# A change to a kernel

A Trainium2 kernel in Tile for eight cores. Each change is traced through the code before it is run; then its result is given, and at the end why.

## The inputs

From the reference program:

~~~python
D_MODEL = 1024
BATCH = 1
SEQ = 256
DEPTH = 1
GRID_W = 64
D_MIX = D_MODEL
D_CONV = D_MIX // 2
D_ATTN = D_MIX - D_CONV
HEAD_DIM = 64
N_HEADS = D_ATTN // HEAD_DIM
CONV_WIDTH = 31
NA_ROWS = 8
NA_COLS = 16
D_FF = -(-8 * D_MODEL // (3 * 256)) * 256
D_IN = 2 * D_CONV + 3 * D_ATTN
EPS = 1e-6
DEPTH_2 = 2
CHUNK = 64
ATTN_WIDTH = D_MODEL // 2
ATTN_HEADS = ATTN_WIDTH // HEAD_DIM
ROPE_DIM = HEAD_DIM // 4
ROPE_THETA = 500000.0
IDX_HEADS = 4
IDX_DIM = 64
IDX_SCALE = (IDX_DIM ** -0.5) * (IDX_HEADS ** -0.5)
TOPK_MAX = 256
QBLOCK = 64
CONV_WIDTH_2 = D_MODEL // 2
CONV_GROUPS = 8
CONV_K = 3
N_BRANCH = 2
MLP_HIDDEN = 4 * D_MODEL
PROJ_SIZES = (ATTN_WIDTH, ATTN_WIDTH, ATTN_WIDTH, IDX_HEADS * IDX_DIM, IDX_DIM, IDX_HEADS,
              CONV_WIDTH_2, CONV_WIDTH_2, CONV_WIDTH_2, N_BRANCH * D_MODEL)
IN_COLS = sum(PROJ_SIZES)
_drawn_inputs = setup_float32
def setup_float32(seed=0):
    out = dict(first_inputs(seed))
    for name, value in second_inputs(seed + 1).items():
        if name != "x":
            out[name + "_2"] = value
    return out
def setup_float32(seed=0):
    import zlib
    import numpy as np
    out = dict(_drawn_inputs(seed))
    spreads = {}
    factors = {'q_norm_g': 5.871,
     'k_norm_g': 7.095,
     'conv_ln_g': 2.86,
     'conv_ln_b': 3.057,
     'norm_final_2': 23.686,
     'rpb': 7.03,
     'norm2_g': 4.217,
     'norm_mix_2': 3.178,
     'norm_mlp_2': 9.408}
    for name, (base, spread) in spreads.items():
        noise = np.random.default_rng([zlib.crc32(name.encode()), seed]).standard_normal(out[name].shape)
        drawn = base * np.exp(spread * noise) if base else spread * noise
        out[name] = __import__('jax').numpy.asarray(drawn.astype(out[name].dtype))
    for name, factor in factors.items():
        out[name] = (out[name] * factor).astype(out[name].dtype)
    return out
def setup_inputs():
    return {k: jnp.asarray(v).astype(jnp.bfloat16) for k, v in setup_float32(0).items()}
~~~

## The kernel

This version passes the check below. Parts that the changes do not touch are left out, as marked.

~~~python
import numpy as np
import ml_dtypes
from concourse import mybir
import concourse.bass as bass
BF = mybir.dt.bfloat16
HF = mybir.dt.float16
F32 = mybir.dt.float32
ACT = mybir.ActivationFunctionType
ALU = mybir.AluOpType
AX = mybir.AxisListType
ENG = mybir.EngineType
G = [list(range(8))]
R8 = ("core_a", "core_b", "hbm")
EPS = 1e-6
NEG = -1e30
DEPTH = 3
def input_shard_spec():
    return {
        "rpb": (None, R8, None, None),
        "dw_kernel": (None, None, R8),
        "dw_bias": (None, R8),
        "conv_w_2": (None, None, R8),
        "w_gate": (None, None, R8),
        "w_up": (None, None, R8),
        "w_down": (None, R8, None),
        "w_mlp_up_2": (None, None, R8),
        "w_mlp_down_2": (None, R8, None),
    }
def _consts():
    bf = ml_dtypes.bfloat16
    ident = np.eye(128, dtype=np.float32)
# ... lines 32 to 38 left out
    rep = np.zeros((128, 128), np.float32)
    for p in range(128):
        rep[p % 32, p] = 1.0
    perm = np.zeros((128, 16), np.float32)
# ... lines 43 to 64 left out
    return c1, c2, cf, adm.astype(bf), ocs
def kernel(tc, ins, outs):
    with tc.manual_schedule(engines={ENG.PE, ENG.Activation, ENG.DVE, ENG.SP}):
        _body(tc, ins, outs)
def _body(tc, ins, outs):
# ... lines 70 to 73 left out
    with tc.sbuf_pool(name="wp", bufs=1) as wp, tc.sbuf_pool(name="ap", bufs=1) as sp, \
            tc.psum_pool(name="ps", bufs=1) as pp:
        def T(name, shape, dt=F32, pool=sp, tag=None, bufs=1):
            return pool.tile(list(shape), dt, name=name, tag=tag or name, bufs=bufs)
        def bank(dt=F32):
            return pp.tile([128, 512 if dt == F32 else 1024], dt, name="bank", tag="bank", bufs=7)
        def xchg(pairs, kind):
            with tc.collective(replica_groups=G, shared_outs=[d for d, _ in pairs], sems=len(pairs)) as cc:
                incs = []
                for s, (dst, src) in zip(cc.sems, pairs):
                    kw = {"repeat": "R p f -> S p R f"} if kind == "ag" else {"rearrange": "R p S f -> S p R f"}
                    if kind == "mix":
                        kw = {"rearrange": "R p S f -> S p R f"} if len(src.shape) == 3 else {"repeat": "R p f -> S p R f"}
                    incs.append(cc.remote_dma_broadcast_einops(dst, src, remote_sem=s, **kw))
                for s, inc, (dst, _) in zip(cc.sems, incs, pairs):
                    cc.wait_inc(s, inc, acquire=[dst])
        mm = nc.tensor.matmul
        V_, A_, P_ = nc.vector, nc.scalar, nc.gpsimd
        wdmas = []
        def wload(out, in_):
            d = nc.sync.dma_start(out=out, in_=in_)
            if len(wdmas) >= DEPTH:
                tc.add_manual_dep(d.ins, wdmas[-DEPTH].ins.name, mybir.DependencyInfo(mybir.DependencyClass.Sync, mybir.DependencyReason.DATA), reason="throttle")
            wdmas.append(d)
# ... lines 98 to 100 left out
        dbank = pp.tile([128, 512], F32, name="dbank", tag="dbank", bufs=1)
        def warm(n):
            for _ in range(n):
                mm(dbank[:], lhsT=dum[:, 0:128], rhs=dum[:], start=True, stop=True)
# ... lines 105 to 108 left out
        A_.dma_start(out=c1[:], in_=nc.inline_tensor(c1_np, name="c1c")[:])
        A_.dma_start(out=vtA[:], in_=ins["norm1_g"][0].rearrange("(k p) -> k p", p=128))
        nc.sync.dma_start(out=xt[:, 1, :], in_=ins["x"][0, 128:256, :])
        ident, rev, ones = c1[:, 0:128], c1[:, 128:256], c1[:, 256:384]
# ... lines 113 to 121 left out
        P_.dma_start(out=vtB[0:31, :], in_=ins["dw_kernel"][0])
        P_.dma_start(out=vtB[31:32, :], in_=ins["dw_bias"][:, :])
        P_.dma_start(out=vtB[32:33, :], in_=ins["q_norm_g"][:, :])
        P_.dma_start(out=vtB[33:34, :], in_=ins["k_norm_g"][:, :])
# ... lines 126 to 142 left out
        mask01, negm, rep, perm = c2[:, 0:256], c2[:, 256:512], c2[0:32, 512:640], c2[0:16, 640:656]
# ... lines 144 to 154 left out
        oC, oS = ocs[:, 0:32], ocs[:, 32:64]
# ... lines 156 to 169 left out
        LD = {}
        def load_in(l):
            wv = ins["w_in_2"][l].rearrange("(k p) c -> p k c", p=128)
            wiq = T(f"wiq{l}", [128, 8, 324], BF, wp)
# ... lines 174 to 182 left out
            LD["in", l] = (wa, wiq, wgt)
        def load_w8(nm, key, l):
            w = T(f"{key}{l}", [128, 4, 1024], BF, wp, "w8", 6)
            v = ins[nm][l].rearrange("(k p) c -> p k c", p=128)
            for j in range(4):
                wload(w[:, j, :], v[:, j, :])
            LD[key, l] = w
        def load_up(l):
            w = T(f"up{l}", [128, 8, 512], BF, wp, "w8", 6)
            v = ins["w_mlp_up_2"][l].rearrange("(k p) c -> p k c", p=128)
            for j in range(4):
                wload(w[:, 2 * j:2 * j + 2, :], v[:, 2 * j:2 * j + 2, :])
            LD["up", l] = w
        def load_m(l):
            w = T(f"wm{l}", [128, 8, 1024], BF, wp, "w16", 2)
            v = ins["w_mix_out_2"][l].rearrange("(k p) c -> p k c", p=128)
            for j in range(8):
                wload(w[:, j, :], v[:, j, :])
            LD["m", l] = w
# ... lines 202 to 209 left out
        mhalf = T("mhalf", [128, 4])
# ... lines 211 to 213 left out
        uus = []
# ... lines 215 to 230 left out
        for t in range(2):
            b0, b1 = bank(BF), bank(BF)
            xb.append((b0, b1))
            for k in range(8):
                nc.tensor.transpose((b0 if k < 4 else b1)[:, 128 * (k % 4):128 * (k % 4) + 128], xt[:, t, 128 * k:128 * k + 128], ident)
        def xev(t, j):
            V_.tensor_tensor(h1[:, 4 * j:4 * j + 4, 128 * t:128 * t + 128], xb[t][j][:, 0:512].rearrange("p (k t) -> p k t", t=128), g1[:, 4 * j:4 * j + 4].unsqueeze(2).to_broadcast([128, 4, 128]), ALU.mult)
        xev(0, 0)
# ... lines 239 to 249 left out
        VB = T("VB", [64, 34])
# ... lines 251 to 265 left out
        for t in range(2):
            A_.activation(th[:, t, :], pz[t][:, 64:128], ACT.Tanh, scale=rx[:, 2 + t:3 + t])
            V_.tensor_scalar(as_[:, t, :], pz[t][:, 0:64], rx[:, t:t + 1], None, ALU.mult)
        for t in range(2):
            V_.scalar_tensor_tensor(u[:, t, :], th[:, t, :], 1.0, as_[:, t, :], ALU.add, ALU.mult)
        for t in range(2):
            for k in range(8):
# ... lines 273 to 288 left out
        V_.reduce_sum(s4[:], sq1[:], axis=AX.X)
        V_.tensor_scalar(s4[:], s4[:], 1.0 / 64, EPS, ALU.mult, ALU.add)
        r4 = T("r4", [128, 4])
        P_.tensor_tensor(r4[:], s4[:], mhalf[:], ALU.pow)
        gqk = T("gqk", [64, 1])
        V_.tensor_scalar(gqk[:], VB[:, 32:33], VB[:, 33:34], 0.125, ALU.mult, ALU.mult)
        for t in range(2):
            V_.tensor_scalar(vb[:, t, :], pzq[t][:, 128:192], rx[:, t:t + 1], None, ALU.mult)
        bias = T("bias", [128, 2, 256], BF)
        V_.tensor_tensor(bias[:], raw[:].rearrange("p t a b -> p t (a b)"), mask01.unsqueeze(1).to_broadcast([128, 2, 256]), ALU.mult)
        qn = T("qn", [128, 4, 64], HF)
        V_.tensor_tensor(qn[:], z4, r4[:].unsqueeze(2).to_broadcast([128, 4, 64]), ALU.mult)
        V_.tensor_tensor(bias[:], bias[:], negm.unsqueeze(1).to_broadcast([128, 2, 256]), ALU.add)
        yc = T("yc", [64, 8, 32], HF)
        A_.activation(yc[:].rearrange("p s t -> p (s t)"), pc[0:64, 0:256], ACT.Identity, bias=dwb, scale=0.5)
        convr = T("convr", [64, 8, 32], HF)
        xchg([(convr[:], yc[:])], "a2a")
        bq = [bank(HF), bank(HF)]
        for t in range(2):
# ... lines 308 to 310 left out
        kT = T("kT", [64, 256], HF)
        V_.tensor_scalar(qT[:], bq[0][0:64, 0:256], gqk[:], None, ALU.mult)
        A_.copy(kT[:], bq[1][0:64, 0:256])
        X = T("X0", [128, 8, 32], F32, sp, "X", 2)
        VC = T("VC", [128, 64])
        VD = T("VD", [128, 64])
        dcw = T("dcw", [128, 6, 64], BF)
        lnv = T("lnv", [64, 16])
        bx = bank(BF)
        for k in range(8):
            nc.tensor.transpose(bx[:, 32 * k:32 * k + 32], xo[:, 128 * k:128 * k + 128], ident[0:32, 0:32])
        nc.tensor.transpose(bx[:, 256:384], vtC[:], ident)
        nc.tensor.transpose(bx[:, 384:512], vtD[:], ident)
        pS = [bank(), bank()]
        for t in range(2):
            mm(pS[t][:, 0:256], lhsT=rev, rhs=bias[:, t, :], start=True, stop=False)
            mm(pS[t][:, 0:256], lhsT=qT[:, 128 * t:128 * t + 128], rhs=kT[:], start=False, stop=True)
        def softmax(pS, n, mid):
            nm = T(f"nm{n}", [128, 2], F32, sp, "nm")
            P = T(f"P{n}", [128, 2, 256], HF, sp, "P")
            sm = T(f"sm{n}", [128, 2], F32, sp, "sm")
            dg = T(f"dg{n}", [128, 2, 128], HF, sp, "dg")
            PT = T(f"PT{n}", [128, 2, 256], HF, sp, "PT")
            for t in range(2):
                V_.tensor_reduce(nm[:, t:t + 1], pS[t][:, 0:256], AX.X, ALU.max, negate=True)
                A_.activation(P[:, t, :], pS[t][:, 0:256], ACT.Exp, bias=nm[:, t:t + 1], accum_out=sm[:, t:t + 1])
            mid()
            for t in range(2):
                V_.reciprocal(sm[:, t:t + 1], sm[:, t:t + 1])
                V_.tensor_scalar(dg[:, t, :], identh, sm[:, t:t + 1], None, ALU.mult)
            b = [bank(), bank()]
            for t in range(2):
                for kt in range(2):
                    mm(b[kt][:, 128 * t:128 * t + 128], lhsT=P[:, t, 128 * kt:128 * kt + 128], rhs=dg[:, t, :], start=True, stop=True)
            V_.tensor_copy(PT[:, 0, :], b[0][:, 0:256])
            A_.copy(PT[:, 1, :], b[1][:, 0:256])
            return PT
        y2 = T("y2", [64, 8, 32], F32, sp, "k0")
        mv = T("mv", [32, 4])
        d2 = T("d2", [32, 2, 32])
        pl = bank()
        def mid1():
            V_.tensor_copy(VC[:, 0:56], bx[:, 256:312])
            V_.tensor_copy(VD[:, 0:56], bx[:, 384:440])
            A_.activation(y2[:], convr[:], ACT.Square)
            for r in range(8):
                mm(pl[0:32, 0:1], lhsT=convr[:, r, :], rhs=ones[0:64, 0:1], start=(r == 0), stop=(r == 7))
            for r in range(8):
                mm(pl[0:32, 1:2], lhsT=y2[:, r, :], rhs=onesf[0:64, 0:1], start=(r == 0), stop=(r == 7))
        PT = softmax(pS, "a", mid1)
        g2 = VC[:, 8:16]
        gmix = [VC[:, 16:24], VC[:, 24:32]]
        gmlp = [VC[:, 32:40], VC[:, 40:48]]
        gfin = VC[:, 48:56]
        V_.tensor_scalar(mv[:, 0:2], pl[0:32, 0:2], 1.0 / 512, None, ALU.mult)
        V_.scalar_tensor_tensor(mv[:, 2:3], mv[:, 0:1], mv[:, 0:1], mv[:, 1:2], ALU.mult, ALU.subtract)
        V_.tensor_scalar(mv[:, 2:3], mv[:, 2:3], -1.0, EPS, ALU.mult, ALU.add)
        P_.tensor_tensor(mv[:, 3:4], mv[:, 2:3], mhalf[0:32, 0:1], ALU.pow)
        po = bank()
        for kt in range(2):
            mm(po[64:128, 0:256], lhsT=vb[:, kt, :], rhs=PT[:, kt, :], start=(kt == 0), stop=(kt == 1))
        oT = T("oT", [128, 8, 32], HF)
        A_.copy(oT[64:128].rearrange("p s t -> p (s t)"), po[64:128, 0:256])
        mixr = T("mixr", [128, 8, 32], HF)
        xchg([(mixr[64:128], oT[64:128])], "a2a")
        V_.tensor_scalar(lnv[:], VD[0:64, 0:16], 0.5, None, ALU.mult)
        V_.tensor_scalar(d2[:, 0, :], id32f, mv[:, 0:1], None, ALU.mult)
        V_.tensor_scalar(d2[:, 1, :], id32f, mv[:, 3:4], None, ALU.mult)
        pb = bank()
        mm(pb[0:64, 0:64], lhsT=onesf[0:32, :], rhs=d2[:], start=True, stop=True)
        yn = T("yn", [64, 8, 32], F32, sp, "k1")
        b832 = lambda a: a.unsqueeze(1).to_broadcast([64, 8, 32])
        v832 = lambda a: a.unsqueeze(2).to_broadcast([64, 8, 32])
        V_.tensor_tensor(yn[:], convr[:], b832(pb[0:64, 0:32]), ALU.subtract)
        V_.tensor_tensor(yn[:], yn[:], b832(pb[0:64, 32:64]), ALU.mult)
        V_.tensor_tensor(yn[:], yn[:], v832(lnv[:, 0:8]), ALU.mult)
        V_.tensor_tensor(yn[:], yn[:], v832(lnv[:, 8:16]), ALU.add)
        th2 = T("th2", [64, 8, 32])
        A_.activation(th2[:], yn[:], ACT.Tanh)
        A_.preload_act_table_set("sqrt_and_others")
        V_.scalar_tensor_tensor(mixr[0:64], th2[:], 1.0, yn[:], ALU.add, ALU.mult)
        V_.tensor_copy(X[:], bx[:, 0:256].rearrange("p (k t) -> p k t", t=32))
        for j in range(6):
            V_.tensor_scalar(dcw[64:128, j, :], ident[64:128, 64:128], VD[64:128, 50 + j:51 + j], None, ALU.mult)
        warm(4)
        H = lambda a: slice(4 * a, 4 * a + 4)
        v3 = lambda b: b[:, 0:128].rearrange("p (m t) -> p m t", t=32)
        class Norm:
            def __init__(self, g, n):
                self.g, self.n = g, n
                self.sq = T(f"sq{n}", [128, 8, 32], BF, sp, "sq")
                self.xg = T(f"xg{n}", [128, 8, 32], F32, sp, "xg")
                self.b = bank()
            def half(self, X, a):
                A_.activation(self.sq[:, H(a), :], X[:, H(a), :], ACT.Square)
                P_.tensor_tensor(self.xg[:, H(a), :], X[:, H(a), :], self.g[:, H(a)].unsqueeze(2).to_broadcast([128, 4, 32]), ALU.mult)
                for k in range(4 * a, 4 * a + 4):
                    mm(self.b[:, 0:32], lhsT=ones, rhs=self.sq[:, k, :], start=(k == 0), stop=(k == 7))
            def finish(self):
                r = T(f"r{self.n}", [128, 32], F32, sp, "r")
                A_.activation(r[:], self.b[:, 0:32], ACT.Sqrt, bias=eps[:], scale=1.0 / 1024)
                V_.reciprocal(r[:], r[:])
                h = T(f"h{self.n}", [128, 8, 32], HF, sp, "h", 2)
                for a in range(2):
                    V_.tensor_tensor(h[:, H(a), :], self.xg[:, H(a), :], r[:].unsqueeze(1).to_broadcast([128, 4, 32]), ALU.mult)
                return h
        def gather(h, n, extra=()):
            hT = T(f"hT{n}", [128, 8, 8, 32], HF, sp, "big4", 5)
            xchg([(hT[:, :, H(a), :].rearrange("p r m t -> p r (m t)"), h[:, H(a), :].rearrange("p m t -> p (m t)")) for a in range(2)] + list(extra), "ag")
            return hT
        def down(X, aT, w, sizes, norm, n):
            pt = T(f"pt{n}", [128, 8, 8, 32], BF, sp, "big4", 5)
            nk = len(sizes)
            for m in range(8):
                b = bank()
                for k in range(nk):
                    mm(b[:, 0:256], lhsT=w[0:sizes[k], k, 128 * m:128 * m + 128], rhs=aT[0:sizes[k], k, :], start=(k == 0), stop=(k == nk - 1))
                dst, src = pt[:, :, m, :], b[:, 0:256].rearrange("p (s t) -> p s t", t=32)
                if m % 2 == 0:
                    V_.tensor_copy(dst, src)
                else:
                    A_.copy(dst, src)
            rv = T(f"rv{n}", [128, 8, 8, 32], BF, sp, "big4", 5)
            xchg([(rv[:, :, H(a), :].rearrange("p r m t -> p r (m t)"), pt[:, :, H(a), :].rearrange("p s m t -> p s (m t)")) for a in range(2)], "a2a")
            Xn = T(f"X{n}", [128, 8, 32], F32, sp, "X", 2)
            for a in range(2):
                warm(2 if a == 0 else 4)
                b = bank()
                for r in range(8):
                    mm(b[:, 0:128], lhsT=ident, rhs=rv[:, r, H(a), :], start=(r == 0), stop=(r == 7))
                V_.tensor_tensor(Xn[:, H(a), :], v3(b), X[:, H(a), :], ALU.add)
                norm.half(Xn, a)
            warm(3)
            return Xn
        X1 = T("X1", [128, 8, 32], F32, sp, "X", 2)
        nrm = Norm(g2, "n2")
        for a in range(2):
            b = bank()
            for m in range(4 * a, 4 * a + 4):
                for k in range(8):
                    mm(b[:, 32 * (m % 4):32 * (m % 4) + 32], lhsT=wo[:, k, 128 * m:128 * m + 128], rhs=mixr[:, k, :], start=(k == 0), stop=(k == 7))
            V_.tensor_tensor(X1[:, H(a), :], v3(b), X[:, H(a), :], ALU.add)
            nrm.half(X1, a)
        X = X1
        load_in(1)
        load_w8("w_conv_out_2", "cv", 1)
        load_w8("w_attn_out_2", "at", 1)
        load_m(1)
        h = nrm.finish()
        A_.preload_act_table_set("exp_and_others")
        hT = gather(h, "g2")
        warm(7)
        aT = T("aT0", [128, 4, 256], BF, sp, "aT")
        SZ = [128, 128, 96]
        pf = [bank() for _ in range(6)]
        for a in range(2):
            for f in range(3):
                n = SZ[f]
                for s, w in enumerate((wg, wu)):
                    for k in range(4 * a, 4 * a + 4):
                        mm(pf[2 * f + s][0:n, 0:256], lhsT=w[:, k, 128 * f:128 * f + n], rhs=hT[:, :, k, :], start=(k == 0), stop=(k == 7))
        for f in range(3):
            n = SZ[f]
            tf = T(f"tf{f}", [128, 256], F32, sp, "tf", 2)
            A_.activation(tf[0:n], pf[2 * f][0:n, 0:256], ACT.Tanh, scale=0.5)
            V_.scalar_tensor_tensor(tf[0:n], tf[0:n], 1.0, pf[2 * f][0:n, 0:256], ALU.add, ALU.mult)
            V_.scalar_tensor_tensor(aT[0:n, f, :], tf[0:n], 0.5, pf[2 * f + 1][0:n, 0:256], ALU.mult, ALU.mult)
        A_.preload_act_table_set("sqrt_and_others")
        nrm = Norm(gmix[0], "m0")
        X = down(X, aT, wd, SZ, nrm, "f")
        for l in range(2):
            wa, wiq, wgt = LD["in", l]
            wcv, wat, wm = LD["cv", l], LD["at", l], LD["m", l]
            h = nrm.finish()
            A_.preload_act_table_set("exp_and_others")
            t1 = T(f"t1{l}", [16, 5, 32], F32, sp, "t1")
            t2 = T(f"t2{l}", [16, 5, 32], F32, sp, "t2")
            iqb = T(f"iqb{l}", [64, 160], HF, sp, "iqb")
            parts = ((128, 1, 256), (0, 4, 0))
            pis = [bank(), bank()]
            for (c0, na, w0), pi in zip(parts, pis):
                for j in range(na):
                    for k in range(8):
                        mm(pi[0:64, 32 * j:32 * j + 32], lhsT=wiq[:, k, w0 + 64 * j:w0 + 64 * j + 64], rhs=h[:, k, :], start=(k == 0), stop=(k == 7))
                A_.copy(iqb[:, c0:c0 + 32 * na], pi[0:64, 0:32 * na])
            for c0, na, w0 in parts:
                pp_ = bank()
                mm(pp_[0:16, 0:32 * na], lhsT=perm, rhs=iqb[0:16, c0:c0 + 32 * na], start=True, stop=True)
                cN = lambda a: a.unsqueeze(1).to_broadcast([16, na, 32])
                iv = iqb[0:16, c0:c0 + 32 * na].rearrange("p (a t) -> p a t", t=32)
                V_.tensor_tensor(t1[:, 0:na], iv, cN(oC), ALU.mult)
                V_.tensor_tensor(t2[:, 0:na], pp_[0:16, 0:32 * na].rearrange("p (a t) -> p a t", t=32), cN(oS), ALU.mult)
                V_.tensor_tensor(iv, t1[:, 0:na], t2[:, 0:na], ALU.add)
            ikT = T(f"ikT{l}", [64, 8, 32], HF, sp, "ikT")
            hT = gather(h, f"gm{l}", [(ikT[:], iqb[:, 128:160])])
            pw = bank()
            for hd in range(4):
                for k in range(8):
                    mm(pw[32 * hd:32 * hd + 32, 0:4], lhsT=h[:, k, :], rhs=wiq[:, k, 320:324], start=(k == 0), stop=(k == 7))
            iw = T(f"iw{l}", [128, 1], F32, sp, "iw")
            iwj = T(f"iwj{l}", [128, 4], F32, sp, "iwj")
            V_.scalar_tensor_tensor(iwj[:], pw[:, 0:4], 1.0, dia, ALU.mult, ALU.mult, accum_out=iw[:])
            warm(2)
            pA = [bank(), bank()]
            for a in range(2):
                for i, s in enumerate((2, 0)):
                    for k in range(4 * a, 4 * a + 4):
                        mm(pA[i][:, 0:256], lhsT=wa[:, k, s:s + 2, :], rhs=hT[:, :, k, :], start=(k == 0), stop=(k == 7))
            qk = T(f"qk{l}", [64, 2, 256], HF, sp, "qk")
            cBC = T(f"cBC{l}", [128, 2, 256], F32, sp, "cBC")
            A_.copy(qk[:, 1, :], pA[0][0:64, 0:256])
            A_.copy(cBC[64:128, 1, :], pA[0][64:128, 0:256])
            A_.activation(qk[:, 0, :], pA[1][0:64, 0:256], ACT.Copy, scale=0.125)
            pL = bank()
            for hd in range(4):
                mm(pL[32 * hd:32 * hd + 32, 0:256], lhsT=iqb[:, 32 * hd:32 * hd + 32], rhs=ikT[:], start=True, stop=True)
            rl = T(f"rl{l}", [128, 256], F32, sp, "rl")
            V_.tensor_scalar(rl[:], pL[:, 0:256], 0.0, iw[:], ALU.max, ALU.mult)
            pD = bank()
            for k in range(8):
                mm(pD[64:128, 0:256], lhsT=wa[:, k, 4, :], rhs=hT[:, :, k, :], start=(k == 0), stop=(k == 7))
            pX = bank()
            mm(pX[0:32, 0:256], lhsT=ident[0:32, 0:32], rhs=adm[:], start=True, stop=False)
            mm(pX[0:32, 0:256], lhsT=sel, rhs=rl[:], start=False, stop=True)
            uu = uus[l]
            V_.tensor_tensor(uu[64:128, 2:258], cBC[64:128, 1, :], pD[64:128, 0:256], ALU.mult)
            pP = bank()
            for i in (1, 0):
                mm(pP[0:16, 256 * i:256 * i + 256], lhsT=perm, rhs=qk[0:16, i, :], start=True, stop=True)
            zp = T(f"zp{l}", [16, 2, 256], F32, sp, "zp")
            A_.copy(zp[:].rearrange("p a t -> p (a t)"), pP[0:16, :])
            A_.copy(cBC[64:128, 0, :], pA[1][64:128, 0:256])
            u1 = T(f"u1{l}", [16, 2, 256], F32, sp, "u1")
            for i in (1, 0):
                P_.tensor_tensor(u1[:, i, :], qk[0:16, i, :], rC, ALU.mult)
                P_.tensor_tensor(zp[:, i, :], zp[:, i, :], rS, ALU.mult)
                P_.tensor_tensor(qk[0:16, i, :], u1[:, i, :], zp[:, i, :], ALU.add)
            pcv = bank()
            for j in range(3):
                mm(pcv[64:128, 0:256], lhsT=dcw[64:128, 3 * l + j, :], rhs=uu[64:128, j:j + 256], start=(j == 0), stop=(j == 2))
            pv = bank()
            for r in range(8):
                o = pv[32 * (r % 4):32 * (r % 4) + 32, 64 * (r // 4):64 * (r // 4) + 64]
                for k in range(8):
                    mm(o, lhsT=hT[:, r, k, :], rhs=wa[:, k, 5, :], start=(k == 0), stop=(k == 7))
            v2 = T(f"v{l}", [128, 2, 64], HF, sp, "v")
            A_.copy(v2[:].rearrange("p a d -> p (a d)"), pv[:, 0:128])
            sd = T(f"sd{l}", [128, 8, 2, 32], HF, sp, "sd")
            for s in range(2):
                pg = bank()
                for k in range(8):
                    mm(pg[:, 0:256], lhsT=wgt[:, k, s, :], rhs=hT[:, :, k, :], start=(k == 0), stop=(k == 7))
                A_.activation(sd[:, :, s, :], pg[:, 0:256].rearrange("p (s t) -> p s t", t=32), ACT.Tanh, scale=0.5)
            sc = T(f"sc{l}", [32, 256], F32, sp, "sc")
            m8 = T(f"m8{l}", [32, 8], F32, sp, "m8", 2)
            cv = T(f"cv{l}", [128, 8, 32], HF, sp, "cv")
            src = pX[0:32, 0:256]
            for it in range(8):
                V_.max(m8[:], src)
                V_.match_replace(sc[:], m8[:], src, -3e38)
                src = sc[:]
                if it == 2:
                    V_.tensor_tensor(cv[64:128].rearrange("p s t -> p (s t)"), cBC[64:128, 0, :], pcv[64:128, 0:256], ALU.mult)
            mb = T(f"mb{l}", [32, 256], BF, sp, "mb")
            V_.tensor_scalar(mb[:], sc[:], -2e38, NEG, ALU.is_gt, ALU.mult)
            cr = T(f"cr{l}", [128, 8, 32], HF, sp, "cr")
            gr = T(f"gr{l}", [128, 8, 64], HF, sp, "gr")
            kr = T(f"kr{l}", [64, 8, 256], HF, sp, "big4", 5)
            vr = T(f"vr{l}", [128, 8, 128], HF, sp, "vr")
            qr = T(f"qr{l}", [64, 8, 32], HF, sp, "qr")
            xchg([(vr[:], v2[:].rearrange("p a d -> p (a d)")),
                  (kr[:], qk[:, 1, :]),
                  (qr[:], qk[:, 0, :].rearrange("p (s t) -> p s t", t=32)),
                  (cr[64:128], cv[64:128]), (gr[:], sd[:].rearrange("p s a t -> p s (a t)"))], "mix")
            crn = T(f"crn{l}", [128, 4, 32], HF, sp, "crn")
            crv = cr[64:128].rearrange("p (k two) t -> p two k t", two=2)
            A_.copy(crn[0:64], crv[:, 0])
            A_.copy(crn[64:128], crv[:, 1])
            pS = [bank(), bank()]
            for gq in range(2):
                for q4 in range(4):
                    mm(pS[gq][32 * q4:32 * q4 + 32, 0:256], lhsT=qr[:, 4 * gq + q4, :], rhs=kr[:, 4 * gq + q4, :], start=True, stop=False, skip_group_check=True)
            pyc = bank()
            for m in range(8):
                for k in range(4):
                    mm(pyc[:, 32 * m:32 * m + 32], lhsT=wcv[:, k, 128 * m:128 * m + 128], rhs=crn[:, k, :], start=(k == 0), stop=(k == 3))
            mc = T(f"mc{l}", [128, 8, 32], HF, sp, "mc")
            V_.scalar_tensor_tensor(mc[:], gr[:, :, 32:64], 1.0, pyc[:, 0:256].rearrange("p (m t) -> p m t", t=32), ALU.add, ALU.mult)
            bm = [bank(), bank()]
            def mixmm(rhs, ks, first, last):
                for m in range(8):
                    for k in ks:
                        mm(bm[m // 4][:, 32 * (m % 4):32 * (m % 4) + 32], lhsT=wm[:, k, 128 * m:128 * m + 128], rhs=rhs[:, k, :],
                           start=(first and m % 4 == 0 and k == ks[0]), stop=(last and k == ks[-1]), skip_group_check=True)
            mixmm(mc, range(8), True, False)
            for gq in range(2):
                mm(pS[gq][:, 0:256], lhsT=rep, rhs=mb[:], start=False, stop=True, skip_group_check=True)
            PT = softmax(pS, f"b{l}", lambda: warm(3))
            A_.preload_act_table_set("sqrt_and_others")
            po = bank()
            for hd in range(8):
                for kt in range(2):
                    mm(po[64 * (hd % 2):64 * (hd % 2) + 64, 32 * (hd // 2):32 * (hd // 2) + 32], lhsT=vr[:, hd, 64 * kt:64 * kt + 64], rhs=PT[:, kt, 32 * hd:32 * hd + 32], start=(kt == 0), stop=(kt == 1))
            ao = T(f"ao{l}", [128, 4, 32], HF, sp, "ao")
            V_.tensor_copy(ao[:].rearrange("p s t -> p (s t)"), po[:, 0:128])
            ma = T(f"ma{l}", [128, 8, 32], HF, sp, "ma")
            for a in range(2):
                b = bank()
                for m in range(4 * a, 4 * a + 4):
                    for k in range(4):
                        mm(b[:, 32 * (m % 4):32 * (m % 4) + 32], lhsT=wat[:, k, 128 * m:128 * m + 128], rhs=ao[:, k, :], start=(k == 0), stop=(k == 3))
                V_.scalar_tensor_tensor(ma[:, H(a), :], gr[:, H(a), 0:32], 1.0, v3(b), ALU.add, ALU.mult)
            mixmm(ma, range(0, 4), False, False)
            mixmm(ma, range(4, 8), False, True)
            Xm = T(f"Xm{l}", [128, 8, 32], F32, sp, "X", 2)
            nrm = Norm(gmlp[l], f"p{l}")
            for a in range(2):
                V_.scalar_tensor_tensor(Xm[:, H(a), :], v3(bm[a]), 0.5, X[:, H(a), :], ALU.mult, ALU.add)
                nrm.half(Xm, a)
            warm(3)
            X = Xm
            if l == 0:
# ... lines 633 to 635 left out
            h = nrm.finish()
            hT = gather(h, f"gp{l}")
            warm(7)
            aT = T(f"aT{l + 1}", [128, 4, 256], BF, sp, "aT")
            pu = [bank() for _ in range(4)]
            for a in range(2):
                for f in range(4):
                    for k in range(4 * a, 4 * a + 4):
                        mm(pu[f][:, 0:256], lhsT=wup[:, k, 128 * f:128 * f + 128], rhs=hT[:, :, k, :], start=(k == 0), stop=(k == 7))
            for f in range(4):
                rl2 = T(f"rl2{l}{f}", [128, 256], F32, sp, "rl2", 2)
                A_.activation(rl2[:], pu[f][:, 0:256], ACT.Relu)
                V_.tensor_tensor(aT[:, f, :], rl2[:], pu[f][:, 0:256], ALU.mult)
            nrm = Norm(gmix[1] if l == 0 else gfin, f"e{l}")
            X = down(X, aT, wdn, [128] * 4, nrm, f"d{l}")
        h = nrm.finish()
        fo = T("fo", [32, 1024], BF, sp, "vr", 1)
        for a in range(2):
            b = bank(HF)
            for k in range(4):
                nc.tensor.transpose(b[0:32, 128 * k:128 * k + 128], h[:, 4 * a + k, :], identh)
            if a == 0:
                V_.tensor_copy(fo[:, 0:512], b[0:32, 0:512])
            else:
                A_.copy(fo[:, 512:1024], b[0:32, 0:512])
        fr = T("fr", [32, 8, 1024], BF, wp, "w16", 2)
        xchg([(fr[:, :, 512 * a:512 * a + 512], fo[:, 512 * a:512 * a + 512]) for a in range(2)], "ag")
        ov = out[0].rearrange("(r t) d -> t r d", t=32)
        for a in range(2):
            nc.sync.dma_start(out=ov[:, :, 512 * a:512 * a + 512], in_=fr[:, :, 512 * a:512 * a + 512])
~~~

## The check

Each version is built for the chip and then run in the instruction-level simulator with its race detector on. The run must end, and the outputs must be finite and agree with the reference within bounds. A version can fail by a data race, a semaphore race, a deadlock, NaN or inf, wrong values, a read of memory that it has not written, or a refusal by the build. The simulator fills memory that was never written with NaN and refuses most reads of bytes that still belong to an earlier tile. Tile gives a tile its slot at its first write; tiles of one tag take their slots in the order in which the code first writes them, while other ready work may be reordered; a deadlock over slots is found when the kernel is built. The race detector takes semaphore waits and drains, with what follows from them, as order. Queue order serves between TensorE's matmuls and transposes, except in the row-tile case below; on another engine it does not order a compute instruction's write after an earlier compute instruction's read, whatever the distance. It also counts as data races, when nothing orders them, two engines on one PSUM bank and 32-partition quadrant, reads included; two matmuls from different row tiles of one tiling mode into one bank and quadrant; and two Pool instructions in which different Q7 cores both read or both write the same 16 partitions, the cores being counted from each operand's start partition. A wait on an engine's compute instruction covers its earlier compute instructions. Most reads of SBUF or PSUM bytes last written under another tensor's name are refused, padding included.

## Change 1, to the kernel above

~~~diff
--- before.py
+++ after.py
@@ -325,7 +325,7 @@
         for t in range(2):
             mm(pS[t][:, 0:256], lhsT=rev, rhs=bias[:, t, :], start=True, stop=False)
             mm(pS[t][:, 0:256], lhsT=qT[:, 128 * t:128 * t + 128], rhs=kT[:], start=False, stop=True)
-        def softmax(pS, n, mid):
+        def softmax(pS, n, mid, mid2):
             nm = T(f"nm{n}", [128, 2], F32, sp, "nm")
             P = T(f"P{n}", [128, 2, 256], HF, sp, "P")
             sm = T(f"sm{n}", [128, 2], F32, sp, "sm")
@@ -342,6 +342,7 @@
             for t in range(2):
                 for kt in range(2):
                     mm(b[kt][:, 128 * t:128 * t + 128], lhsT=P[:, t, 128 * kt:128 * kt + 128], rhs=dg[:, t, :], start=True, stop=True)
+            mid2()
             V_.tensor_copy(PT[:, 0, :], b[0][:, 0:256])
             A_.copy(PT[:, 1, :], b[1][:, 0:256])
             return PT
@@ -357,15 +358,16 @@
                 mm(pl[0:32, 0:1], lhsT=convr[:, r, :], rhs=ones[0:64, 0:1], start=(r == 0), stop=(r == 7))
             for r in range(8):
                 mm(pl[0:32, 1:2], lhsT=y2[:, r, :], rhs=onesf[0:64, 0:1], start=(r == 0), stop=(r == 7))
-        PT = softmax(pS, "a", mid1)
+        def mid2():
+            V_.tensor_scalar(mv[:, 0:2], pl[0:32, 0:2], 1.0 / 512, None, ALU.mult)
+            V_.scalar_tensor_tensor(mv[:, 2:3], mv[:, 0:1], mv[:, 0:1], mv[:, 1:2], ALU.mult, ALU.subtract)
+            V_.tensor_scalar(mv[:, 2:3], mv[:, 2:3], -1.0, EPS, ALU.mult, ALU.add)
+            P_.tensor_tensor(mv[:, 3:4], mv[:, 2:3], mhalf[0:32, 0:1], ALU.pow)
+        PT = softmax(pS, "a", mid1, mid2)
         g2 = VC[:, 8:16]
         gmix = [VC[:, 16:24], VC[:, 24:32]]
         gmlp = [VC[:, 32:40], VC[:, 40:48]]
         gfin = VC[:, 48:56]
-        V_.tensor_scalar(mv[:, 0:2], pl[0:32, 0:2], 1.0 / 512, None, ALU.mult)
-        V_.scalar_tensor_tensor(mv[:, 2:3], mv[:, 0:1], mv[:, 0:1], mv[:, 1:2], ALU.mult, ALU.subtract)
-        V_.tensor_scalar(mv[:, 2:3], mv[:, 2:3], -1.0, EPS, ALU.mult, ALU.add)
-        P_.tensor_tensor(mv[:, 3:4], mv[:, 2:3], mhalf[0:32, 0:1], ALU.pow)
         po = bank()
         for kt in range(2):
             mm(po[64:128, 0:256], lhsT=vb[:, kt, :], rhs=PT[:, kt, :], start=(kt == 0), stop=(kt == 1))
@@ -374,6 +376,7 @@
         mixr = T("mixr", [128, 8, 32], HF)
         xchg([(mixr[64:128], oT[64:128])], "a2a")
         V_.tensor_scalar(lnv[:], VD[0:64, 0:16], 0.5, None, ALU.mult)
+        V_.tensor_copy(X[:], bx[:, 0:256].rearrange("p (k t) -> p k t", t=32))
         V_.tensor_scalar(d2[:, 0, :], id32f, mv[:, 0:1], None, ALU.mult)
         V_.tensor_scalar(d2[:, 1, :], id32f, mv[:, 3:4], None, ALU.mult)
         pb = bank()
@@ -389,10 +392,7 @@
         A_.activation(th2[:], yn[:], ACT.Tanh)
         A_.preload_act_table_set("sqrt_and_others")
         V_.scalar_tensor_tensor(mixr[0:64], th2[:], 1.0, yn[:], ALU.add, ALU.mult)
-        V_.tensor_copy(X[:], bx[:, 0:256].rearrange("p (k t) -> p k t", t=32))
-        for j in range(6):
-            V_.tensor_scalar(dcw[64:128, j, :], ident[64:128, 64:128], VD[64:128, 50 + j:51 + j], None, ALU.mult)
-        warm(4)
+        warm(5)
         H = lambda a: slice(4 * a, 4 * a + 4)
         v3 = lambda b: b[:, 0:128].rearrange("p (m t) -> p m t", t=32)
         class Norm:
@@ -421,9 +421,13 @@
         def down(X, aT, w, sizes, norm, n):
             pt = T(f"pt{n}", [128, 8, 8, 32], BF, sp, "big4", 5)
             nk = len(sizes)
+            first = [bank() for _ in range(4)]
+            for k in range(nk):
+                for m in range(4):
+                    mm(first[m][:, 0:256], lhsT=w[0:sizes[k], k, 128 * m:128 * m + 128], rhs=aT[0:sizes[k], k, :], start=(k == 0), stop=(k == nk - 1))
             for m in range(8):
-                b = bank()
-                for k in range(nk):
+                b = first[m] if m < 4 else bank()
+                for k in range(nk if m >= 4 else 0):
                     mm(b[:, 0:256], lhsT=w[0:sizes[k], k, 128 * m:128 * m + 128], rhs=aT[0:sizes[k], k, :], start=(k == 0), stop=(k == nk - 1))
                 dst, src = pt[:, :, m, :], b[:, 0:256].rearrange("p (s t) -> p s t", t=32)
                 if m % 2 == 0:
@@ -434,7 +438,7 @@
             xchg([(rv[:, :, H(a), :].rearrange("p r m t -> p r (m t)"), pt[:, :, H(a), :].rearrange("p s m t -> p s (m t)")) for a in range(2)], "a2a")
             Xn = T(f"X{n}", [128, 8, 32], F32, sp, "X", 2)
             for a in range(2):
-                warm(2 if a == 0 else 4)
+                warm(2 if a == 0 else 1)
                 b = bank()
                 for r in range(8):
                     mm(b[:, 0:128], lhsT=ident, rhs=rv[:, r, H(a), :], start=(r == 0), stop=(r == 7))
@@ -476,6 +480,8 @@
             V_.scalar_tensor_tensor(tf[0:n], tf[0:n], 1.0, pf[2 * f][0:n, 0:256], ALU.add, ALU.mult)
             V_.scalar_tensor_tensor(aT[0:n, f, :], tf[0:n], 0.5, pf[2 * f + 1][0:n, 0:256], ALU.mult, ALU.mult)
         A_.preload_act_table_set("sqrt_and_others")
+        for j in range(6):
+            V_.tensor_scalar(dcw[64:128, j, :], ident[64:128, 64:128], VD[64:128, 50 + j:51 + j], None, ALU.mult)
         nrm = Norm(gmix[0], "m0")
         X = down(X, aT, wd, SZ, nrm, "f")
         for l in range(2):
@@ -486,21 +492,28 @@
             t1 = T(f"t1{l}", [16, 5, 32], F32, sp, "t1")
             t2 = T(f"t2{l}", [16, 5, 32], F32, sp, "t2")
             iqb = T(f"iqb{l}", [64, 160], HF, sp, "iqb")
-            parts = ((128, 1, 256), (0, 4, 0))
-            pis = [bank(), bank()]
-            for (c0, na, w0), pi in zip(parts, pis):
-                for j in range(na):
-                    for k in range(8):
-                        mm(pi[0:64, 32 * j:32 * j + 32], lhsT=wiq[:, k, w0 + 64 * j:w0 + 64 * j + 64], rhs=h[:, k, :], start=(k == 0), stop=(k == 7))
-                A_.copy(iqb[:, c0:c0 + 32 * na], pi[0:64, 0:32 * na])
-            for c0, na, w0 in parts:
-                pp_ = bank()
-                mm(pp_[0:16, 0:32 * na], lhsT=perm, rhs=iqb[0:16, c0:c0 + 32 * na], start=True, stop=True)
+            pk, pi = bank(), bank()
+            for j in (4, 0, 1, 2, 3):
+                for k in range(8):
+                    o = pk[0:64, 0:32] if j == 4 else pi[0:64, 32 * j:32 * j + 32]
+                    mm(o, lhsT=wiq[:, k, 64 * j:64 * j + 64], rhs=h[:, k, :], start=(k == 0), stop=(k == 7))
+                if j == 1:
+                    pr0 = bank()
+                    mm(pr0[0:16, 0:32], lhsT=perm, rhs=iqb[0:16, 128:160], start=True, stop=True)
+                if j == 4:
+                    A_.copy(iqb[:, 128:160], pk[0:64, 0:32])
+            A_.copy(iqb[:, 0:128], pi[0:64, 0:128])
+            def rope_own(pr, c0, na):
                 cN = lambda a: a.unsqueeze(1).to_broadcast([16, na, 32])
                 iv = iqb[0:16, c0:c0 + 32 * na].rearrange("p (a t) -> p a t", t=32)
                 V_.tensor_tensor(t1[:, 0:na], iv, cN(oC), ALU.mult)
-                V_.tensor_tensor(t2[:, 0:na], pp_[0:16, 0:32 * na].rearrange("p (a t) -> p a t", t=32), cN(oS), ALU.mult)
+                V_.tensor_tensor(t2[:, 0:na], pr[0:16, 0:32 * na].rearrange("p (a t) -> p a t", t=32), cN(oS), ALU.mult)
                 V_.tensor_tensor(iv, t1[:, 0:na], t2[:, 0:na], ALU.add)
+            rope_own(pr0, 128, 1)
+            warm(1)
+            pr1 = bank()
+            mm(pr1[0:16, 0:128], lhsT=perm, rhs=iqb[0:16, 0:128], start=True, stop=True)
+            rope_own(pr1, 0, 4)
             ikT = T(f"ikT{l}", [64, 8, 32], HF, sp, "ikT")
             hT = gather(h, f"gm{l}", [(ikT[:], iqb[:, 128:160])])
             pw = bank()
@@ -510,44 +523,45 @@
             iw = T(f"iw{l}", [128, 1], F32, sp, "iw")
             iwj = T(f"iwj{l}", [128, 4], F32, sp, "iwj")
             V_.scalar_tensor_tensor(iwj[:], pw[:, 0:4], 1.0, dia, ALU.mult, ALU.mult, accum_out=iw[:])
-            warm(2)
+            warm(4)
             pA = [bank(), bank()]
-            for a in range(2):
-                for i, s in enumerate((2, 0)):
-                    for k in range(4 * a, 4 * a + 4):
-                        mm(pA[i][:, 0:256], lhsT=wa[:, k, s:s + 2, :], rhs=hT[:, :, k, :], start=(k == 0), stop=(k == 7))
             qk = T(f"qk{l}", [64, 2, 256], HF, sp, "qk")
             cBC = T(f"cBC{l}", [128, 2, 256], F32, sp, "cBC")
+            pL, pX, pD = bank(), bank(), bank()
+            for i, s, a in ((0, 2, 0), (1, 0, 0), (0, 2, 1)):
+                for k in range(4 * a, 4 * a + 4):
+                    mm(pA[i][:, 0:256], lhsT=wa[:, k, s:s + 2, :], rhs=hT[:, :, k, :], start=(k == 0), stop=(k == 7))
             A_.copy(qk[:, 1, :], pA[0][0:64, 0:256])
             A_.copy(cBC[64:128, 1, :], pA[0][64:128, 0:256])
-            A_.activation(qk[:, 0, :], pA[1][0:64, 0:256], ACT.Copy, scale=0.125)
-            pL = bank()
             for hd in range(4):
                 mm(pL[32 * hd:32 * hd + 32, 0:256], lhsT=iqb[:, 32 * hd:32 * hd + 32], rhs=ikT[:], start=True, stop=True)
             rl = T(f"rl{l}", [128, 256], F32, sp, "rl")
             V_.tensor_scalar(rl[:], pL[:, 0:256], 0.0, iw[:], ALU.max, ALU.mult)
-            pD = bank()
-            for k in range(8):
-                mm(pD[64:128, 0:256], lhsT=wa[:, k, 4, :], rhs=hT[:, :, k, :], start=(k == 0), stop=(k == 7))
-            pX = bank()
+            for k in range(4, 8):
+                mm(pA[1][:, 0:256], lhsT=wa[:, k, 0:2, :], rhs=hT[:, :, k, :], start=False, stop=(k == 7))
+            A_.activation(qk[:, 0, :], pA[1][0:64, 0:256], ACT.Copy, scale=0.125)
             mm(pX[0:32, 0:256], lhsT=ident[0:32, 0:32], rhs=adm[:], start=True, stop=False)
+            pP = [bank(), bank()]
+            mm(pP[1][0:16, 0:256], lhsT=perm, rhs=qk[0:16, 1, :], start=True, stop=True)
             mm(pX[0:32, 0:256], lhsT=sel, rhs=rl[:], start=False, stop=True)
-            uu = uus[l]
-            V_.tensor_tensor(uu[64:128, 2:258], cBC[64:128, 1, :], pD[64:128, 0:256], ALU.mult)
-            pP = bank()
-            for i in (1, 0):
-                mm(pP[0:16, 256 * i:256 * i + 256], lhsT=perm, rhs=qk[0:16, i, :], start=True, stop=True)
+            mm(pP[0][0:16, 0:256], lhsT=perm, rhs=qk[0:16, 0, :], start=True, stop=True)
             zp = T(f"zp{l}", [16, 2, 256], F32, sp, "zp")
-            A_.copy(zp[:].rearrange("p a t -> p (a t)"), pP[0:16, :])
-            A_.copy(cBC[64:128, 0, :], pA[1][64:128, 0:256])
             u1 = T(f"u1{l}", [16, 2, 256], F32, sp, "u1")
             for i in (1, 0):
+                A_.copy(zp[:, i, :], pP[i][0:16, 0:256])
                 P_.tensor_tensor(u1[:, i, :], qk[0:16, i, :], rC, ALU.mult)
                 P_.tensor_tensor(zp[:, i, :], zp[:, i, :], rS, ALU.mult)
                 P_.tensor_tensor(qk[0:16, i, :], u1[:, i, :], zp[:, i, :], ALU.add)
-            pcv = bank()
-            for j in range(3):
-                mm(pcv[64:128, 0:256], lhsT=dcw[64:128, 3 * l + j, :], rhs=uu[64:128, j:j + 256], start=(j == 0), stop=(j == 2))
+            for k in range(8):
+                mm(pD[64:128, 0:256], lhsT=wa[:, k, 4, :], rhs=hT[:, :, k, :], start=(k == 0), stop=(k == 7))
+            uu = uus[l]
+            A_.copy(cBC[64:128, 0, :], pA[1][64:128, 0:256])
+            sd = T(f"sd{l}", [128, 8, 2, 32], HF, sp, "sd")
+            for s in range(2):
+                pg = bank()
+                for k in range(8):
+                    mm(pg[:, 0:256], lhsT=wgt[:, k, s, :], rhs=hT[:, :, k, :], start=(k == 0), stop=(k == 7))
+                A_.activation(sd[:, :, s, :], pg[:, 0:256].rearrange("p (s t) -> p s t", t=32), ACT.Tanh, scale=0.5)
             pv = bank()
             for r in range(8):
                 o = pv[32 * (r % 4):32 * (r % 4) + 32, 64 * (r // 4):64 * (r // 4) + 64]
@@ -555,12 +569,9 @@
                     mm(o, lhsT=hT[:, r, k, :], rhs=wa[:, k, 5, :], start=(k == 0), stop=(k == 7))
             v2 = T(f"v{l}", [128, 2, 64], HF, sp, "v")
             A_.copy(v2[:].rearrange("p a d -> p (a d)"), pv[:, 0:128])
-            sd = T(f"sd{l}", [128, 8, 2, 32], HF, sp, "sd")
-            for s in range(2):
-                pg = bank()
-                for k in range(8):
-                    mm(pg[:, 0:256], lhsT=wgt[:, k, s, :], rhs=hT[:, :, k, :], start=(k == 0), stop=(k == 7))
-                A_.activation(sd[:, :, s, :], pg[:, 0:256].rearrange("p (s t) -> p s t", t=32), ACT.Tanh, scale=0.5)
+            pcv = bank()
+            for j in range(3):
+                mm(pcv[64:128, 0:256], lhsT=dcw[64:128, 3 * l + j, :], rhs=uu[64:128, j:j + 256], start=(j == 0), stop=(j == 2))
             sc = T(f"sc{l}", [32, 256], F32, sp, "sc")
             m8 = T(f"m8{l}", [32, 8], F32, sp, "m8", 2)
             cv = T(f"cv{l}", [128, 8, 32], HF, sp, "cv")
@@ -569,7 +580,9 @@
                 V_.max(m8[:], src)
                 V_.match_replace(sc[:], m8[:], src, -3e38)
                 src = sc[:]
-                if it == 2:
+                if it == 0:
+                    V_.tensor_tensor(uu[64:128, 2:258], cBC[64:128, 1, :], pD[64:128, 0:256], ALU.mult)
+                if it == 3:
                     V_.tensor_tensor(cv[64:128].rearrange("p s t -> p (s t)"), cBC[64:128, 0, :], pcv[64:128, 0:256], ALU.mult)
             mb = T(f"mb{l}", [32, 256], BF, sp, "mb")
             V_.tensor_scalar(mb[:], sc[:], -2e38, NEG, ALU.is_gt, ALU.mult)
@@ -578,34 +591,36 @@
             kr = T(f"kr{l}", [64, 8, 256], HF, sp, "big4", 5)
             vr = T(f"vr{l}", [128, 8, 128], HF, sp, "vr")
             qr = T(f"qr{l}", [64, 8, 32], HF, sp, "qr")
-            xchg([(vr[:], v2[:].rearrange("p a d -> p (a d)")),
+            xchg([(cr[64:128], cv[64:128]), (gr[:], sd[:].rearrange("p s a t -> p s (a t)")),
+                  (vr[:], v2[:].rearrange("p a d -> p (a d)")),
                   (kr[:], qk[:, 1, :]),
-                  (qr[:], qk[:, 0, :].rearrange("p (s t) -> p s t", t=32)),
-                  (cr[64:128], cv[64:128]), (gr[:], sd[:].rearrange("p s a t -> p s (a t)"))], "mix")
+                  (qr[:], qk[:, 0, :].rearrange("p (s t) -> p s t", t=32))], "mix")
             crn = T(f"crn{l}", [128, 4, 32], HF, sp, "crn")
             crv = cr[64:128].rearrange("p (k two) t -> p two k t", two=2)
             A_.copy(crn[0:64], crv[:, 0])
             A_.copy(crn[64:128], crv[:, 1])
+            pyc = bank()
+            for m in range(8):
+                for k in range(4):
+                    mm(pyc[:, 32 * m:32 * m + 32], lhsT=wcv[:, k, 128 * m:128 * m + 128], rhs=crn[:, k, :], start=(k == 0), stop=(k == 3))
             pS = [bank(), bank()]
             for gq in range(2):
                 for q4 in range(4):
                     mm(pS[gq][32 * q4:32 * q4 + 32, 0:256], lhsT=qr[:, 4 * gq + q4, :], rhs=kr[:, 4 * gq + q4, :], start=True, stop=False, skip_group_check=True)
-            pyc = bank()
-            for m in range(8):
-                for k in range(4):
-                    mm(pyc[:, 32 * m:32 * m + 32], lhsT=wcv[:, k, 128 * m:128 * m + 128], rhs=crn[:, k, :], start=(k == 0), stop=(k == 3))
+            for gq in range(2):
+                mm(pS[gq][:, 0:256], lhsT=rep, rhs=mb[:], start=False, stop=True, skip_group_check=True)
             mc = T(f"mc{l}", [128, 8, 32], HF, sp, "mc")
-            V_.scalar_tensor_tensor(mc[:], gr[:, :, 32:64], 1.0, pyc[:, 0:256].rearrange("p (m t) -> p m t", t=32), ALU.add, ALU.mult)
             bm = [bank(), bank()]
             def mixmm(rhs, ks, first, last):
                 for m in range(8):
                     for k in ks:
                         mm(bm[m // 4][:, 32 * (m % 4):32 * (m % 4) + 32], lhsT=wm[:, k, 128 * m:128 * m + 128], rhs=rhs[:, k, :],
                            start=(first and m % 4 == 0 and k == ks[0]), stop=(last and k == ks[-1]), skip_group_check=True)
-            mixmm(mc, range(8), True, False)
-            for gq in range(2):
-                mm(pS[gq][:, 0:256], lhsT=rep, rhs=mb[:], start=False, stop=True, skip_group_check=True)
-            PT = softmax(pS, f"b{l}", lambda: warm(3))
+            def midl():
+                V_.scalar_tensor_tensor(mc[:], gr[:, :, 32:64], 1.0, pyc[:, 0:256].rearrange("p (m t) -> p m t", t=32), ALU.add, ALU.mult)
+                warm(1)
+                mixmm(mc, range(8), True, False)
+            PT = softmax(pS, f"b{l}", midl, lambda: warm(1))
             A_.preload_act_table_set("sqrt_and_others")
             po = bank()
             for hd in range(8):
~~~

### Trace

1. The hunks in order:
 - `softmax` gains `mid2`, called after the `dg` matmuls and before the `PT` copies.
 - The `mv` chain (reads `pl`, writes `mv`) moves into `mid2`.
 - The copy `X` from `bx` moves up. The `dcw` writes move down to just before the first `down`. Warm counts change (`dbank`).
 - `down` opens `first`, four "bank" tiles, with k outside m.
 - Layer start: `pk`, `pi`, `pr0`, `pr1` replace `pis`, `pp_`; touches `iqb`, `t1`, `t2`.
 - Attention projections: `pA`, `pL`, `pX`, `pD`, and `pP` as two banks are reordered. `sd` moves before `pv`, `pcv` after it. The `uu` write moves into the top-k loop at `it == 0`, the `cv` product to `it == 3`.
 - The "mix" exchange is reordered; `pyc` goes before `pS`, the `rep` matmuls follow `pS` directly, and the `mc` work becomes `midl`.

2. Is `mv` complete when read? `mid1` writes `pl[0:32, 0:2]` by two eight-step groups on PE. `mid2` runs after `mid1`, reads `pl` on DVE and writes `mv[:, 0:3]`; Pool writes `mv[:, 3:4]` from SBUF only. `d2` reads columns 0 and 3 after the call. One PSUM tensor per instruction, Pool off PSUM: legal. Banks live around it: `bx`, `pS` (2), `pl`, `b` (2), at most six of seven, then `po` as others free. Closed.

3. The moved `X` copy reads `bx[:, 0:256]`, written by the eight transposes of `xo` well before it, and `X0` is the first tile of tag "X". `dcw` reads `VD[:, 50:56]`; `mid1` copies columns 0 to 55, so the last index, 55, is covered. The first reader of `dcw` is `pcv` in layer 0, after the new place. Both are sound.

4. Can `down` run out of banks? In the first call six `pf` banks precede it. `first[0]` takes the seventh slot. `first[1]` to `first[3]` need three `pf` banks, which ScalarE and DVE free as they build `aT`; f = 0 frees two and f = 1 frees two more. Those operations need no PE work still queued behind the waiting matmul. So k = 0, m = 3 may wait but will go on. In the layer call four `pu` banks plus three free slots give the same.
 Does k outside m break accumulation? The Trainium skill's PSUM page says `first_mm` clears bits over its own 2 KiB bank and quadrants. Each `first[m]` has its own bank: k = 0 starts, k = 1 adds, and k = 2 (96 rows) or k = 3 stops. For m = 4 to 7 the old loop runs; for m < 4 the range is empty. `nrm.b` is first written in `half`, later. No fault.

5. Layer start. j runs 4, 0, 1, 2, 3. At j = 4, `wiq` columns 256 to 319 go to `pk`, then ScalarE copies to `iqb[:, 128:160]`. At j = 1 `pr0` reads `iqb[0:16, 128:160]`, already written. j = 0 to 3 fill `pi` columns 0 to 127, one completed group after another. `rope_own(pr0, 128, 1)` updates `iqb` before the gather; `pr1` reads `iqb[0:16, 0:128]` after its copy. `t1[:, 0:na]` and `t2` are written before being read. Four banks. All reads follow their writers.

6. Projections. `pA[1]` starts at k = 0 and resumes with `start=False` at k = 4 after `pA[0]` and `pL`; those are other banks, so its bits survive. `pX` opens with `adm`, `pP[1]` intervenes in its own bank, then `sel` adds. The `zp` copies are per i, from `pP[i][0:16, 0:256]`; Pool then works on SBUF. First-write order is `pA[0]`, `pA[1]`, `pL`, `pX`, `pP[1]`, `pP[0]`, `pD`: exactly seven. `pg` needs one freed: `pA[0]` goes after two ScalarE copies and `pL` after `rl`, neither waiting on `pg`. This closes.

7. Does `pcv` still read a written `uu`? The old code wrote `V_.tensor_tensor(uu[64:128, 2:258], cBC[64:128, 1, :], pD[64:128, 0:256], ALU.mult)` before the convolution matmuls. Now `uu = uus[l]` stands alone after `pD`, and the code next issues

 `mm(pcv[64:128, 0:256], lhsT=dcw[64:128, 3 * l + j, :], rhs=uu[64:128, j:j + 256], ...)`

 for j = 0, 1, 2, before `sc`, `m8` and the top-k loop. The `uu` write comes only at `if it == 0:` inside that loop, after the first `max` and `match_replace`.
 Dependencies are recorded in code order. At the read, the last writer of `uu` is whatever set up `uus`; the DVE write is seen afterwards, as a write after a read, so DVE waits for PE and not the reverse. The order is therefore definite: no race, but the convolution never sees this layer's product. j = 0 reads columns 0 to 255, j = 1 columns 1 to 256, j = 2 columns 2 to 257.

8. What lies in those columns? The lines filling `uus = []` are left out (215 to 230). Only columns 0 and 1 need a preset there, since the printed write supplied 2 to 257. `uus[l]` is indexed by layer, so layer 1 does not inherit layer 0's product. If the setup clears only the two pad columns, PE reads 256 never-written columns, which hold NaN. If it clears the whole tile, the convolution is zero: `cv` is zero, the conv branch contributes nothing, and the values are finite but wrong. Which one cannot be settled here, but neither is right.

9. Could a deadlock come before it? At `pcv` up to seven banks can be live, for example `pA[1]`, `pX`, `pD`, two `pg`, `pv` and `pcv`. The DVE loop at `it == 0` needs `pX`, then waits for the `pcv` matmuls before writing `uu`. PE does not wait for that write. `it == 3` needs `pcv`, already issued. No cycle.

10. The rest, briefly. In "mix", the sources with three dimensions are `cv`, `sd` and `qk[:, 0, :]` rearranged; `v2` and `qk[:, 1, :]` have two, so the keyword choice is unchanged by the reorder. `rep` now adds to `pS` straight after the score matmuls: both use row position 0, and the score matmuls have set the bits of columns 0 to 255 in all four quadrants. `midl` reads `gr` and `pyc`, both ready, and writes `mc` before `mixmm`. Live banks: `pS` 2, `pyc`, `bm` 2, with the `b` pair following: seven at most.

11. Ranking. The one certain fault is the convolution's read of `uu` ahead of its only product write, met in layer 0 on every schedule. The usual need, a two-column causal pad, makes a never-written read the likeliest form. Zero-filled data giving wrong values is second, and NaN reported downstream third. The forecast is failure by a read of unwritten memory.

Verdict before the run: it reads memory that it has not written, or goes out of bounds (chance of passing: 3 in 100).

### Result

The version read memory that it had not written, or went out of bounds.

~~~text
concourse.bass_interp.WorkerFailure: Worker process crashed during simulation: 1 (exit code 1), 2 (exit code 1), 3 (exit code 1), 4 (exit code 1), 5 (exit code 1), 6 (exit code 1), 7 (exit code 1), 8 (exit code 1)
Worker 1 raised RuntimeError: Attempt to read data for sbuf tensor uu0_228 (id: 35) accessed memory that's partially uninitialized
(The other workers' errors are in this exception's `raised`, and on stderr.)
~~~

## Trying a fix

Steps 7 and 8 found this fault: the partly uninitialized sbuf tensor `uu0_228` is layer 0's `uu`, read by `pcv` before its product exists. The matmuls must follow that write; placing them inside `it == 0` also keeps the new top-k overlap.

~~~diff
--- before.py
+++ after.py
@@ -570,7 +570,4 @@
             v2 = T(f"v{l}", [128, 2, 64], HF, sp, "v")
             A_.copy(v2[:].rearrange("p a d -> p (a d)"), pv[:, 0:128])
-            pcv = bank()
-            for j in range(3):
-                mm(pcv[64:128, 0:256], lhsT=dcw[64:128, 3 * l + j, :], rhs=uu[64:128, j:j + 256], start=(j == 0), stop=(j == 2))
             sc = T(f"sc{l}", [32, 256], F32, sp, "sc")
             m8 = T(f"m8{l}", [32, 8], F32, sp, "m8", 2)
@@ -583,4 +580,7 @@
                 if it == 0:
                     V_.tensor_tensor(uu[64:128, 2:258], cBC[64:128, 1, :], pD[64:128, 0:256], ALU.mult)
+                    pcv = bank()
+                    for j in range(3):
+                        mm(pcv[64:128, 0:256], lhsT=dcw[64:128, 3 * l + j, :], rhs=uu[64:128, j:j + 256], start=(j == 0), stop=(j == 2))
                 if it == 3:
                     V_.tensor_tensor(cv[64:128].rearrange("p s t -> p (s t)"), cBC[64:128, 0, :], pcv[64:128, 0:256], ALU.mult)
~~~

The product now fills columns 2 to 257 before the three matmuls read `uu`, and `pcv` is complete in code before `it == 3` reads it. PE waits for DVE at `it == 0`, while DVE then needs only matmuls already issued, so no cycle arises. The bank order is unchanged, with `pD` free once the product is made. The remaining risk is a second fault among the many reordered lines that the first one hid. Chance of passing: 88 in 100.

The patched version passed the check.

The run confirms that nothing else in change 1 fails the check; the patched version was not run on a chip. The patch cures the fault: the convolution now takes the layer's own product. Change 1 is otherwise kept, but the three matmuls can no longer run ahead of the first top-k pass. The `uu` write could instead go back between the `pD` and `pcv` matmuls, at the cost of its place in the loop.

## Why change 1 failed

The deciding rule is Tile's: it derives dependencies from the order in which the code accesses a tile, so a later write waits for an earlier read, not the reverse. Before the change the product stood ahead of the convolution in the code, and that made PE wait for DVE. On a chip the result would be wrong too: in the order of the code the convolution uses whatever bytes SBUF holds, and the layer's product never enters it (not run).

The trace in hindsight. Step 7 decided it, by following the moved `uu` write against the matmuls that read `uu`. Step 8 rested on the left-out lines that fill `uus` and weighed a two-column preset against a fully cleared tile. The message's "partially uninitialized" rules out the fully cleared tile and shows that some bytes had been written; that these are the two pad columns stays likely. The patched version supports steps 2 to 6 and 10 only as far as a simulator pass goes, since it keeps those hunks; it changes the order of `uu` and `pcv` that step 9 examined.

To carry over. When a producer is moved later in the code, list each reader that needs its value and check that the reader still comes after it in the code; Tile orders by code order, so an earlier reader sees the tile before the write.
